# A change to a kernel

A Trainium2 kernel in raw Bass. Each change is traced through the code before it is run; then its result is given, and at the end why.

## The inputs

From the reference program:

~~~python
D_MODEL = 2048
BATCH = 1
SEQ = 256
DEPTH = 2
DEC_BATCH = 1
DEC_SEQ = 32
PAST_LEN = 256
CHUNK = 64
N_MIXERS = 2
N_LRU_LAYERS = (DEPTH + 1) // 2
N_POOL_LAYERS = DEPTH // 2
D_RNN = D_MODEL
LRU_HEADS = 8
LRU_BLOCK = D_RNN // LRU_HEADS
CONV_WIDTH = 4
LRU_C = 8.0
POOL_WINDOWS = (2, 4, 8, 16)
POOL_GROUPS = 4
POOL_GROUP_DIM = D_MODEL // POOL_GROUPS
POOL_STATE = max(POOL_WINDOWS) - 1
MOE_GROUPS = 4
MOE_EXPERTS_PER_GROUP = 4
N_EXPERTS = MOE_GROUPS * MOE_EXPERTS_PER_GROUP
MOE_TOP_K = 2
D_EXPERT = 512
DEEPNORM_ALPHA = (2.0 * DEPTH) ** 0.25
DEEPNORM_BETA = (8.0 * DEPTH) ** -0.25
LN_EPS = 1e-5
kernel_name = "hawk_pool_hmoe_stream_step"
F32 = jnp.float32
~~~

The reference program's inputs, by name, type and shape:

~~~text
x_prompt: float32 [1, 256, 2048]
x_sample: float32 [1, 32, 2048]
state_lru_h: float32 [1, 1, 2048]
state_lru_conv: float32 [1, 1, 3, 2048]
state_pool: float32 [1, 1, 15, 2048]
lru_w_in: float32 [1, 2048, 4096]
lru_conv_w: float32 [1, 4, 2048]
lru_conv_b: float32 [1, 2048]
lru_w_a: float32 [1, 8, 256, 256]
lru_b_a: float32 [1, 8, 256]
lru_w_x: float32 [1, 8, 256, 256]
lru_b_x: float32 [1, 8, 256]
lru_lambda: float32 [1, 2048]
lru_w_out: float32 [1, 2048, 2048]
pool_w: float32 [1, 4, 512, 512]
pool_scale: float32 [1, 2048]
ln_g: float32 [2, 2, 2048]
ln_b: float32 [2, 2, 2048]
moe_router_g_w: float32 [2, 2048, 4]
moe_router_g_b: float32 [2, 4]
moe_router_e_w: float32 [2, 2048, 16]
moe_router_e_b: float32 [2, 16]
moe_w_gate_up: float32 [2, 16, 2048, 1024]
moe_w_down: float32 [2, 16, 512, 2048]
~~~

## The kernel

This version passes the check below. Parts that the changes do not touch are left out, as marked.

~~~python
import numpy as np
import concourse.bass as bass
from concourse import mybir
from contextlib import ExitStack
F32 = mybir.dt.float32
F32R = mybir.dt.float32r
I32 = mybir.dt.int32
ALU = mybir.AluOpType
ACT = mybir.ActivationFunctionType
AX = mybir.AxisListType
D = 2048
KD = D // 128
TP, TS = 256, 32
T = TP + TS
TILES = [(0, 128), (128, 128), (256, 32)]
HEADS = 8
CW = 4
TG = TP + TS + CW - 1
SEAM = TP + CW - 2
UX = TG + CW - 1
NG, NE = 4, 4
FE = 512
KF = FE // 128
W = 96
MORE = T // (W + 1)
PW = 15
PT = TS + PW
ALPHA = 4.0 ** 0.25
EPS = 1e-5
NSLOT, SLOT = 6, 4096
SLOT0 = 4
C_OUT = 3 * HEADS
N_OUT = 8
C_MOE0 = C_OUT + N_OUT
PER_WIN = 24
DN_WIN = 8
C_POOL = C_MOE0 + NG * PER_WIN
C_MOE1 = C_POOL + NG
DONE_MOE0 = C_MOE0
DONE_POOL = DONE_MOE0 + NG * DN_WIN
DONE_MOE1 = DONE_POOL + NG
NPART, PART = 4, 512
PARTS_CHUNK = SLOT // PART
PARTS_GU = 4 * PARTS_CHUNK
PARTS_WIN = NE * PARTS_GU
WINDOW_ORDER = [("gu", 0), ("gu", 1), ("dn", 0), ("gu", 2), ("dn", 1), ("gu", 3), ("dn", 2), ("dn", 3)]
KINDS = [kind for kind, e in WINDOW_ORDER for _ in range(4 if kind == "gu" else 2)]
WINDOW_POS = {we: sum(4 if k == "gu" else 2 for k, _ in WINDOW_ORDER[:i]) for i, we in enumerate(WINDOW_ORDER)}
V_CW, V_CB, V_BA, V_BX, V_LAM, V_LNG, V_LNB, V_SCALE, V_H0, V_CONV0 = 0, 4, 5, 6, 7, 8, 12, 16, 17, 18
def slot_of(n):
    return (n + SLOT0) % NSLOT
def dmas_of(n):
    return 2 if n < C_OUT and n % 3 == 2 else 1
def ready_at(n):
    return 16 * sum(dmas_of(m) for m in range(n % NSLOT, n + 1, NSLOT))
LRU_LINKS = 28
MOE_LINKS = 5
CREDIT = 16
class SelfOrder:
    def __init__(self, eng, sem):
        self.eng, self.sem, self.n, self.i, self.per = eng, sem, 0, None, 0
    def start(self, i, per):
        self.i, self.per, self.n = i, per, 0
    def __call__(self, ins):
        self.n += 1
        ins.then_inc(self.sem, 1)
        self.eng.wait_ge(self.sem, self.n if self.i is None else self.i * self.per + self.n)
    def check(self):
        assert self.n == self.per, (self.n, self.per)
def encoder_step(nc, A, O):
    ctx = ExitStack()
    with ctx:
        def sb(name, shape, dt=F32):
            return ctx.enter_context(nc.sbuf_tensor(name, shape, dt))
        def sem(name):
            return ctx.enter_context(nc.semaphore(name))
        ring = sb("ring", [128, NSLOT, SLOT])
        xT = sb("xT", [128, KD, T])
        z = xT
        xtok = sb("xtok", [128, 3, D])
        arena = sb("arena", [128, 4096])
        prmT = sb("prmT", [128, 24 * KD])
        wrT = sb("wrT", [128, 2, 20, KD])
        brow = sb("brow", [1, 2, 20])
# ... lines 85 to 87 left out
        before = sb("before", [128, 128])
# ... lines 89 to 99 left out
        tiny = sb("tiny", [128, 1])
        mark = sb("mark", [1, 32])
        uext = sb("uext", [128, 2, UX])
        sq = sb("sq", [128, 2, T])
        mean = sb("mean", [128, T])
        rstd = sb("rstd", [128, T])
        nmr = sb("nmr", [128, T])
# ... lines 107 to 124 left out
        ps = ctx.enter_context(nc.psum_tensor("ps", [128, 8, 512], F32))
        def carve(tensor, at, *shape):
            n = int(np.prod(shape))
            v = tensor[:, at:at + n]
            names = " ".join("abc"[:len(shape)])
            kw = {"abc"[i]: s for i, s in enumerate(shape[1:], 1)}
            return v.rearrange(f"p ({names}) -> p {names}", **kw) if len(shape) > 1 else v
        whi = sb("whi", [128, NPART, PART], F32R)
        wlo = sb("wlo", [128, NPART, PART], F32R)
        xhi = sb("xhi", [128, KD, W], F32R)
        xlo = sb("xlo", [128, KD, W], F32R)
        osb = carve(arena, 0, D)
        act = [carve(arena, 2048 + 384 * i, KF, W) for i in range(2)]
        th = carve(arena, 2816, FE)
        P = carve(arena, 3328, 3, W)
        S = carve(arena, 3616, T)
        gslot = carve(arena, 3904, NE)
        prow = carve(sq[:, :, :].rearrange("p a t -> p (a t)"), 0, 3, 128)
        xTf = xT[:, :, :].rearrange("p k t -> p (k t)")
        wbase = [arena, xTf]
        wrow = [(b[0:16, 0:512].rearrange("k (p g) -> k p g", g=4),
                 b[0:16, 512:2560].rearrange("k (p g) -> k p g", g=16)) for b in wbase]
        pstrow = arena[0:120, 2560:2816].rearrange("r (a p) -> r a p", a=2)
        prow_out = arena[0:PT, 0:D]
        UC, GG, GS, TR, TX, AA, TL = [carve(arena, i * 2 * TG, 2, TG) for i in range(7)]
        xtf = xtok[:, :, :].rearrange("p i d -> p (i d)")
        yT = carve(xtf, 0, KD, T)
        PX = PW + TP + PW + TS
# ... lines 153 to 157 left out
        ring_ready = [sem(f"ring_ready{i}") for i in range(NSLOT)]
        chunks_done = sem("chunks_done")
        hi_ready, lo_ready, parts_used = sem("hi_ready"), sem("lo_ready"), sem("parts_used")
# ... lines 161 to 184 left out
        two = range(2)
# ... lines 186 to 192 left out
        aux_full = [sem(f"aux_full{i}") for i in two]
        aux_act = [sem(f"aux_act{i}") for i in two]
        aux_dve = [sem(f"aux_dve{i}") for i in two]
        th_ready = [sem(f"th_ready{i}") for i in two]
        gated = [sem(f"gated{i}") for i in two]
        xhi_ready = [sem(f"xhi_ready{i}") for i in two]
        o_act = [sem(f"o_act{i}") for i in two]
        o_dve = [sem(f"o_dve{i}") for i in two]
        vmoe = [sem(f"vmoe{i}") for i in two]
# ... lines 202 to 212 left out
        def ring_at(n):
            return ring[:, slot_of(n), :]
        block = ctx.enter_context(nc.Block())
        @block.sync
        def _(eng):
# ... lines 218 to 221 left out
            def lru_head(h, hh, it):
                for j in range(3):
# ... lines 224 to 233 left out
                    else:
# ... lines 235 to 237 left out
                        for a, w in enumerate((w_a, w_x)):
                            src = w[bass.ds(h * (256 * 256), 256 * 256)]\
                                .rearrange("(k p j) -> p k j", k=2, p=128)
                            eng.dma_start(dst[:, a * 512:(a + 1) * 512].rearrange("p (k j) -> p k j", k=2), src)\
                               .then_inc(ring_ready[slot_of(n)], 16)
            for hh in range(2):
                lru_head(hh, hh, None)
# ... lines 245 to 248 left out
            for i in range(N_OUT):
                n = C_OUT + i
                eng.wait_ge(chunks_done, n - NSLOT + 1)
                eng.dma_start(ring_at(n).rearrange("p (k c) -> p k c", c=256), w_out[:, :, i * 256:(i + 1) * 256])\
                   .then_inc(ring_ready[slot_of(n)], 16)
            def window_loads(l, group, seq, base, first=False):
                def snap(v):
                    return v if isinstance(v, int) else eng.snap(v)
                n = base
                done = DONE_MOE0 if l == 0 else DONE_MOE1
                for kind, e in WINDOW_ORDER:
                    for c in range(4 if kind == "gu" else 2):
                        w, per_expert, k = (gu_w[l], D * 2 * FE, 4) if kind == "gu" else (dn_w[l], FE * D, 2)
                        at = snap(group * (NE * per_expert) + (e * per_expert + c * 128 * SLOT))
                        p = n - base
                        last = (p - NSLOT) % PER_WIN
                        before_w = 0 if p >= NSLOT else 1
                        upto = KINDS[:last + 1]
                        dn_need = snap(seq * DN_WIN + (done + upto.count("dn") - before_w * DN_WIN))
                        lo_need = snap(seq * PARTS_WIN + (l * NG * PARTS_WIN + CREDIT + PARTS_CHUNK *
                                           (upto.count("gu") - before_w * KINDS.count("gu"))))
                        if first and before_w:
                            eng.wait_ge(chunks_done, snap(seq * DN_WIN + (done - NSLOT + 1 + p)))
                        elif KINDS[last] == "dn":
                            eng.wait_ge(chunks_done, dn_need)
                        else:
                            eng.wait_ge(lo_ready, lo_need)
                        src = w[bass.ds(at, 128 * SLOT)].rearrange("(k p f) -> p k f", k=k, p=128)
                        dst = ring_at(n).rearrange("p (k f) -> p k f", k=k)
                        eng.dma_start(dst, src).then_inc(ring_ready[slot_of(n)], 16)
                        n += 1
            extra = 0
            for l, base in enumerate((C_MOE0, C_MOE1)):
                if l == 1:
                    for g in range(NG):
                        n = C_POOL + g
                        if g < 2:
                            lo_need = eng.snap(extra * PARTS_WIN + (CREDIT + NG * PARTS_WIN - (1 - g) * PARTS_CHUNK))
                            eng.wait_ge(lo_ready, lo_need)
                        else:
                            need = eng.snap(extra * DN_WIN + (DONE_POOL - 4 + (g - 1)))
                            eng.wait_ge(chunks_done, need)
                        eng.dma_start(ring_at(n)[:, 0:2048].rearrange("p (k j) -> p k j", k=4), pool_w[g])\
                           .then_inc(ring_ready[slot_of(n)], 16)
                window_loads(l, 0, extra, base, first=True)
                with eng.Fori(1, NG) as w:
# ... lines 295 to 328 left out
        def _(eng):
# ... lines 330 to 337 left out
            def rows(v, src):
                r0, q = (v % 8) * KD, v // 8
                eng.dma_start(prow[r0:r0 + src.shape[0], q, :], src).then_inc(prm_in, 16)
# ... lines 341 to 414 left out
            def layer_norm(n, vec):
                for k in range(KD):
                    if n in (0, 2):
                        eng.wait_ge(z_ready[n], k + 1)
                    elif k == 0:
                        eng.wait_ge(zall[n], 1)
                    if k >= 2:
                        eng.wait_ge(sq_used[n], k - 1)
                    eng.activation(sq[:, k % 2, :], z[:, k, :], ACT.Square).then_inc(sq_ready[n], 1)
                eng.wait_ge(var_ready[n], 1)
                eng.activation(rstd[:, :], rstd[:, :], ACT.Sqrt).then_inc(std_ready[n], 1)
                for k in range(KD):
                    if k % 4 == 0:
                        eng.wait_ge(norm_q[n], k // 4 + 1)
                    g, b = (V_LNG + vec) * KD + k, (V_LNB + vec) * KD + k
                    eng.activation(xT[:, k, :], z[:, k, :], ACT.Identity, scale=prmT[:, g:g + 1],
                                   bias=prmT[:, b:b + 1]).then_inc(x_ready[n], 1)
            def moe(l):
# ... lines 433 to 438 left out
                if l == 0:
                    eng.wait_ge(cstT_full, 1)
                    eng.activation(cstT[:, :], ps[:, 2, 0:128], ACT.Copy).then_inc(cstT_ready, 1)
                    eng.wait_ge(cstT_ready, 1)
                    dst = [O["lru_conv_prompt"][0, 0, k] for k in range(3)] + [O["lru_conv_sample"][0, 0, k] for k in range(3)]
# ... lines 444 to 446 left out
                eng.wait_ge(route_ready[l], 1)
                n_win = eng.value_load(route_i[0:1, l, 0:1], min_val=NG, max_val=NG + MORE)
                base = C_MOE0 if l == 0 else C_MOE1
                done = DONE_MOE0 if l == 0 else DONE_MOE1
                with eng.Fori(0, n_win) as w:
                    seq = w if l == 0 else w + act_extra[0]
                    def high_parts(e, part):
                        n0 = base + WINDOW_POS["gu", e]
                        for q in part:
                            n, at = n0 + q // PARTS_CHUNK, q % PARTS_CHUNK
                            if at == 0:
                                eng.wait_ge(ring_ready[slot_of(n)], seq * 64 + ready_at(n))
                            eng.wait_ge(parts_used, seq * PARTS_WIN + ((l * NG + 0) * PARTS_WIN + e * PARTS_GU + q + 1))
                            eng.activation(whi[:, q % NPART, :], ring_at(n)[:, at * PART:(at + 1) * PART], ACT.Copy)\
                               .then_inc(hi_ready, 1)
                    def transposed(e):
                        eng.wait_ge(aux_full[l], w * 26 + (7 + e))
                        eng.activation(act[e % 2][:, :, :].rearrange("p f w -> p (f w)"), ps[:, 6 + e % 2, 0:KF * W],
                                       ACT.Copy).then_inc(aux_act[l], 1)
                    high_parts(0, range(NPART))
                    eng.wait_ge(aux_full[l], w * 26 + 1)
                    eng.activation(S[0:W, :], ps[0:W, 6, 0:T], ACT.Copy).then_inc(aux_act[l], 1)
                    eng.wait_ge(aux_full[l], w * 26 + 2)
                    eng.activation(gslot[0:W, :], ps[0:W, 7, 0:NE], ACT.Copy, scale=0.5).then_inc(aux_act[l], 1)
                    for q in range(4):
                        eng.wait_ge(aux_full[l], w * 26 + (3 + q))
                        eng.activation(xhi[:, 4 * q:4 * q + 4, :],
                                       ps[:, 6 + q % 2, 0:4 * W].rearrange("p (k w) -> p k w", k=4), ACT.Copy)\
                           .then_inc(xhi_ready[l], 1)
                    for e in range(NE):
                        high_parts(e, range(NPART if e == 0 else 0, PARTS_GU))
                        if e >= 1:
                            transposed(e - 1)
                        eng.wait_ge(parts_used, seq * PARTS_WIN + (l * NG * PARTS_WIN + NPART + (e + 1) * PARTS_GU))
                        eng.activation(th[0:W, :], ps[0:W, 0, :], ACT.Tanh, scale=0.5).then_inc(th_ready[l], 1)
                    transposed(3)
                    eng.wait_ge(chunks_done, seq * DN_WIN + (done + DN_WIN))
                    for b in range(2):
                        last = eng.activation(osb[0:W, b * 512:(b + 1) * 512], ps[0:W, 2 + b, :], ACT.Copy)
                    last.then_inc(o_act[l], 1)
                if l == 0:
                    act_extra.append(eng.snap(n_win - NG))
# ... lines 489 to 506 left out
        def _(eng):
# ... lines 508 to 585 left out
            def layer_norm(n):
                for k in range(KD):
                    eng.wait_ge(sq_ready[n], k + 1)
                    mm(ps[:, 6, 0:T], onesd[:, :], sq[:, k % 2, :], start=(k == 0), stop=(k == KD - 1))\
                        .then_inc(sq_used[n], 1)
                eng.wait_ge(zsum_ready[n], 1)
                mm(ps[:, 7, 0:T], onesd[:, :], zsum[:, :], start=True, stop=True).then_inc(stat_done[n], 1)
            def moe(l):
# ... lines 594 to 620 left out
                n_win = eng.value_load(route_i[0:1, l, 0:1], min_val=NG, max_val=NG + MORE)
                with eng.Fori(0, n_win) as w:
                    seq = w if l == 0 else w + pe_extra[0]
                    def gate_up(e, chunks):
                        if chunks[0] == 0:
                            eng.wait_ge(gated[l], w * 4 + (e + 1))
                        for c in chunks:
                            if e == 0:
                                eng.wait_ge(aux_dve[l], w * 20 + (3 + c))
                            for q in range(c * PARTS_CHUNK, (c + 1) * PARTS_CHUNK):
                                k, half, buf = q // 2, q % 2, q % NPART
                                eng.wait_ge(lo_ready, seq * PARTS_WIN + (l * NG * PARTS_WIN + CREDIT + e * PARTS_GU + q + 1))
                                o = ps[0:W, half, :]
                                mm(o, xhi[:, k, :], whi[:, buf, :], start=(k == 0), stop=False)
                                mm(o, xlo[:, k, :], whi[:, buf, :], start=False, stop=False)
                                mm(o, xhi[:, k, :], wlo[:, buf, :], start=False, stop=(k == KD - 1))\
                                    .then_inc(parts_used, 1)
                    def transpose_act(e):
                        eng.wait_ge(gated[l], w * 4 + (e + 2))
                        if e < 2:
                            eng.wait_ge(aux_dve[l], w * 20 + (5 + e))
                        else:
                            eng.wait_ge(aux_act[l], w * 6 + (1 + e))
                        for f in range(KF):
                            last = nc.tensor.transpose(ps[:, 6 + e % 2, f * W:(f + 1) * W],
                                                       th[0:W, f * 128:(f + 1) * 128], ident[0:W, 0:W])
                        last.then_inc(aux_full[l], 1)
                    def down(e, chunks):
                        if chunks[0] == 0:
                            eng.wait_ge(aux_act[l], w * 6 + (3 + e))
                            if e == 0:
                                eng.wait_ge(o_act[l], w + 1)
                                eng.wait_ge(o_dve[l], w + 1)
                        for c in chunks:
                            n = base + WINDOW_POS["dn", e] + c
                            eng.wait_ge(ring_ready[slot_of(n)], seq * 64 + ready_at(n))
                            wv = ring_at(n).rearrange("p (k f) -> p k f", k=2)
                            for kk in range(2):
                                for j in range(4):
                                    last = mm(ps[0:W, 2 + j, :], act[e % 2][:, 2 * c + kk, :],
                                              wv[:, kk, j * 512:(j + 1) * 512],
                                              start=(e == 0 and c == 0 and kk == 0),
                                              stop=(e == 3 and c == 1 and kk == 1))
                            last.then_inc(chunks_done, 1)
                    eng.wait_ge(P_ready[l], w + 1)
                    eng.wait_ge(aux_dve[l], w * 20 + 1)
                    for i, (t0, m) in enumerate(TILES):
                        last = nc.tensor.transpose(ps[0:W, 6, t0:t0 + m], P[0:m, i, :], ident[0:m, 0:m])
                    last.then_inc(aux_full[l], 1)
                    eng.wait_ge(aux_dve[l], w * 20 + 2)
                    for i in range(3):
                        last = mm(ps[0:W, 7, 0:NE], P[:, i, :], gate4[:, i, :], start=(i == 0), stop=(i == 2))
                    last.then_inc(aux_full[l], 1)
                    for q in range(4):
                        if q < 2:
                            eng.wait_ge(aux_act[l], w * 6 + (1 + q))
                        else:
                            eng.wait_ge(aux_dve[l], w * 20 + (1 + q))
                        for b in range(4):
                            k = 4 * q + b
                            for i in range(3):
                                last = mm(ps[:, 6 + q % 2, b * W:(b + 1) * W], xtok[:, i, k * 128:(k + 1) * 128],
                                          P[:, i, :], start=(i == 0), stop=(i == 2))
                        last.then_inc(aux_full[l], 1)
                    gate_up(0, range(4))
                    for e in range(3):
                        gate_up(e + 1, range(3))
                        transpose_act(e)
                        gate_up(e + 1, range(3, 4))
                        if e < 2:
                            down(e, range(2))
                    down(2, range(1))
                    transpose_act(3)
                    down(2, range(1, 2))
                    down(3, range(2))
                    eng.wait_ge(o_act[l], w + 2)
                    eng.wait_ge(o_dve[l], w + 2)
                    for j in range(KD):
                        if j < 2:
                            eng.wait_ge(aux_act[l], w * 6 + (5 + j))
                        else:
                            eng.wait_ge(aux_dve[l], w * 20 + (5 + j))
                        mm(ps[:, 6 + j % 2, 0:T], osb[0:W, j * 128:(j + 1) * 128], S[0:W, :], start=True, stop=True)\
                            .then_inc(aux_full[l], 1)
                if l == 0:
                    pe_extra.append(eng.snap(n_win - NG))
# ... lines 707 to 735 left out
        def _(eng):
            V = nc.vector
            link = SelfOrder(eng, vself)
            TS_, TT_, STT = V.tensor_scalar, V.tensor_tensor, V.scalar_tensor_tensor
# ... lines 740 to 754 left out
            def signal(s, n=1):
                marks.append(0)
                c = len(marks)
                V.memset(mark[0:1, c:c + 1], 0.0).then_inc(s, n)
# ... lines 759 to 803 left out
                    def prm(v, b):
                        return prmT[:, bass.ds(h * 2 + (b + v * KD), 1)]
# ... lines 806 to 850 left out
            def layer_norm(n):
                V.tensor_reduce(zsum[:, :], z[:, :, :].rearrange("p k t -> p t k"), AX.X, ALU.add)\
                    .then_inc(zsum_ready[n], 1)
                eng.wait_ge(stat_done[n], 1)
                link(V.tensor_copy(mean[:, :], ps[:, 7, 0:T]))
                link(TT_(nmr[:, :], mean[:, :], mean[:, :], ALU.mult))
                link(STT(nmr[:, :], ps[:, 6, 0:T], EPS, nmr[:, :], ALU.add, ALU.subtract))
                TS_(rstd[:, :], nmr[:, :], EPS * 0.5, None, ALU.max).then_inc(var_ready[n], 1)
                eng.wait_ge(std_ready[n], 1)
                link(V.reciprocal(rstd[:, :], rstd[:, :]))
                link(STT(nmr[:, :], mean[:, :], -1.0, rstd[:, :], ALU.mult, ALU.mult))
                for q in range(4):
                    zq = z[:, 4 * q:4 * q + 4, :]
                    link(TT_(zq, zq, rstd[:, :].unsqueeze(1).to_broadcast([128, 4, T]), ALU.mult))
                    TT_(zq, zq, nmr[:, :].unsqueeze(1).to_broadcast([128, 4, T]), ALU.add).then_inc(norm_q[n], 1)
            def bc(v, n):
                return v.to_broadcast([128, 3, n])
            def first_max(out, v, m, tmp, tmp1):
                link(V.tensor_reduce(m[:, :, 0], v[:, :, :], AX.X, ALU.max))
                link(TT_(tmp[:, :, :], v[:, :, :], bc(m[:, :, :], 4), ALU.is_equal))
                fw = firstw[:, :].unsqueeze(1).to_broadcast([128, 3, 4])
                link(TT_(tmp[:, :, :], tmp[:, :, :], fw, ALU.mult))
                link(V.tensor_reduce(tmp1[:, :, 0], tmp[:, :, :], AX.X, ALU.max))
                link(TT_(out[:, :, :], tmp[:, :, :], bc(tmp1[:, :, :], 4), ALU.is_equal))
            def moe(l):
# ... lines 876 to 945 left out
                def one_hot():
                    for i in range(3):
                        ins = TS_(P[:, i, :], iota_f[:, 0:W], slotno[:, i, :], None, ALU.is_equal)
                    return ins.then_inc(P_ready[l], 1)
                one_hot()
                eng.wait_ge(ax_ready[l], KD)
                eng.wait_ge(route_ready[l], 1)
                n_win = eng.value_load(route_i[0:1, l, 0:1], min_val=NG, max_val=NG + MORE)
                base = C_MOE0 if l == 0 else C_MOE1
                done = DONE_MOE0 if l == 0 else DONE_MOE1
                with eng.Fori(0, n_win) as w:
                    seq = w if l == 0 else w + dve_extra[0]
                    lk = SelfOrder(eng, vmoe[l])
                    lk.start(w, MOE_LINKS)
                    def low_parts(e, part):
                        n0 = base + WINDOW_POS["gu", e]
                        for q in part:
                            n, at = n0 + q // PARTS_CHUNK, q % PARTS_CHUNK
                            eng.wait_ge(hi_ready, seq * PARTS_WIN + (l * NG * PARTS_WIN + e * PARTS_GU + q + 1))
                            TT_(wlo[:, q % NPART, :], ring_at(n)[:, at * PART:(at + 1) * PART],
                                whi[:, q % NPART, :].bitcast(F32), ALU.subtract).then_inc(lo_ready, 1)
                    low_parts(0, range(NPART))
                    for q in range(4):
                        eng.wait_ge(xhi_ready[l], w * 4 + (q + 1))
                        TT_(xlo[:, 4 * q:4 * q + 4, :], ps[:, 6 + q % 2, 0:4 * W].rearrange("p (k w) -> p k w", k=4),
                            xhi[:, 4 * q:4 * q + 4, :].bitcast(F32), ALU.subtract).then_inc(aux_dve[l], 1)
                    for e in range(NE):
                        low_parts(e, range(NPART if e == 0 else 0, PARTS_GU))
                        eng.wait_ge(th_ready[l], w * 4 + (e + 1))
                        lk(STT(th[0:W, :], th[0:W, :], 1.0, ps[0:W, 0, :], ALU.add, ALU.mult))
                        if e == 0:
                            eng.wait_ge(aux_act[l], w * 6 + 2)
                        STT(th[0:W, :], th[0:W, :], gslot[0:W, e:e + 1], ps[0:W, 1, :], ALU.mult, ALU.mult)\
                            .then_inc(gated[l], 1)
                    lk(TS_(slotno[:, :, :], slotno[:, :, :], -float(W), None, ALU.add))
                    one_hot()
                    eng.wait_ge(P_ready[l], w + 2)
                    eng.wait_ge(chunks_done, seq * DN_WIN + (done + DN_WIN))
                    for b in range(2, 4):
                        ins = V.tensor_copy(osb[0:W, b * 512:(b + 1) * 512], ps[0:W, 2 + b, :])
                    ins.then_inc(o_dve[l], 1)
                    for j in range(KD):
                        eng.wait_ge(aux_full[l], w * 26 + (11 + j))
                        TT_(z[:, j, :], z[:, j, :], ps[:, 6 + j % 2, 0:T], ALU.add).then_inc(aux_dve[l], 1)
                    lk.check()
                signal(zall[1 + 2 * l], 1)
                eng.wait_ge(zall[1 + 2 * l], 1)
                if l == 0:
                    dve_extra.append(eng.snap(n_win - NG))
            def pool_add(g, extra):
                eng.wait_ge(pst_full, g + 1)
                link(TS_(z[:, 4 * g:4 * g + 4, :], xT[:, 4 * g:4 * g + 4, :], ALPHA, None, ALU.mult))
                eng.wait_ge(chunks_done, extra * DN_WIN + (DONE_POOL + g + 1))
                for b in range(4):
                    k = 4 * g + b
                    c = V_SCALE * KD + k
                    STT(z[:, k, :], ps[:, b, 0:T], prmT[:, c:c + 1], z[:, k, :], ALU.mult, ALU.add)\
                        .then_inc(z_ready[2], 1)
# ... lines 1004 to 1010 left out
            for g in range(NG):
# ... lines 1012 to 1032 left out
                    .then_inc(pool_diff, 1)
                eng.wait_ge(pool_diff, g + 1)
                if g >= 1:
                    pool_add(g - 1, dve_extra[0])
            pool_add(NG - 1, dve_extra[0])
            eng.wait_ge(z_ready[2], KD)
            layer_norm(2)
            link(V.memset(xtok[:, 2, :], 0.0))
# ... lines 1041 to 1043 left out
_INS = ["x_prompt", "x_sample", "state_lru_h", "state_lru_conv", "state_pool", "lru_w_in", "lru_conv_w", "lru_conv_b",
        "lru_w_a", "lru_b_a", "lru_w_x", "lru_b_x", "lru_lambda", "lru_w_out", "pool_w", "pool_scale", "ln_g", "ln_b",
        "moe_router_g_w", "moe_router_g_b", "moe_router_e_w", "moe_router_e_b", "moe_w_gate_up", "moe_w_down"]
_OUTS = [("y_prompt", (1, TP, D)), ("y_sample", (1, TS, D)), ("lru_h_prompt", (1, 1, D)),
         ("lru_conv_prompt", (1, 1, CW - 1, D)), ("pool_prompt", (1, 1, PW, D)), ("lru_h_sample", (1, 1, D)),
         ("lru_conv_sample", (1, 1, CW - 1, D)), ("pool_sample", (1, 1, PW, D))]
def kernel(**inputs):
    import concourse.bacc as bacc
    from concourse.bass_utils import run_bass_kernel_spmd as run
    nc = bacc.Bacc("TRN2", target_bir_lowering=False, num_devices=1)
    arrays = {f"in_{name}": np.ascontiguousarray(inputs[name]) for name in _INS}
    A = {name: nc.dram_tensor(f"in_{name}", arrays[f"in_{name}"].shape, F32, kind="ExternalInput").ap() for name in _INS}
    O = {name: nc.dram_tensor(f"out_{name}", shape, F32, kind="ExternalOutput").ap() for name, shape in _OUTS}
    encoder_step(nc, A, O)
    r = run(nc, [arrays], core_ids=[0])
    return tuple(r.results[0][f"out_{name}"] for name, _ in _OUTS)
~~~

## The check

Each version is built for the chip and then run in the instruction-level simulator with its race detector on. The run must end, and the outputs must be finite and agree with the reference within bounds. A version can fail by a data race, a semaphore race, a deadlock, NaN or inf, wrong values, a read of memory that it has not written, or a refusal by the build. The simulator fills memory that was never written with NaN and refuses most reads of bytes that still belong to an earlier tile. The race detector takes semaphore waits and drains, with what follows from them, as order. Queue order serves between TensorE's matmuls and transposes, except in the row-tile case below; on another engine it does not order a compute instruction's write after an earlier compute instruction's read, whatever the distance. It also counts as data races, when nothing orders them, two engines on one PSUM bank and 32-partition quadrant, reads included; two matmuls from different row tiles of one tiling mode into one bank and quadrant; and two Pool instructions in which different Q7 cores both read or both write the same 16 partitions, the cores being counted from each operand's start partition. A wait on an engine's compute instruction covers its earlier compute instructions. Most reads of SBUF or PSUM bytes last written under another tensor's name are refused, padding included.

## Change 1, to the kernel above

~~~diff
--- before.py
+++ after.py
@@ -33,19 +33,21 @@
 N_OUT = 8
 C_MOE0 = C_OUT + N_OUT
 PER_WIN = 24
-DN_WIN = 8
 C_POOL = C_MOE0 + NG * PER_WIN
 C_MOE1 = C_POOL + NG
-DONE_MOE0 = C_MOE0
-DONE_POOL = DONE_MOE0 + NG * DN_WIN
-DONE_MOE1 = DONE_POOL + NG
 NPART, PART = 4, 512
 PARTS_CHUNK = SLOT // PART
-PARTS_GU = 4 * PARTS_CHUNK
-PARTS_WIN = NE * PARTS_GU
+PARTS_WIN = PER_WIN * PARTS_CHUNK
 WINDOW_ORDER = [("gu", 0), ("gu", 1), ("dn", 0), ("gu", 2), ("dn", 1), ("gu", 3), ("dn", 2), ("dn", 3)]
-KINDS = [kind for kind, e in WINDOW_ORDER for _ in range(4 if kind == "gu" else 2)]
-WINDOW_POS = {we: sum(4 if k == "gu" else 2 for k, _ in WINDOW_ORDER[:i]) for i, we in enumerate(WINDOW_ORDER)}
+CHUNKS_OF = {"gu": 4, "dn": 2}
+WINDOW_POS = {we: sum(CHUNKS_OF[k] for k, _ in WINDOW_ORDER[:i]) for i, we in enumerate(WINDOW_ORDER)}
+WINDOW_PARTS = [(kind, e, q) for kind, e in WINDOW_ORDER for q in range(CHUNKS_OF[kind] * PARTS_CHUNK)]
+GU_END = [(WINDOW_POS["gu", e] + CHUNKS_OF["gu"]) * PARTS_CHUNK for e in range(NE)]
+SILU_AT = {end + NPART - 1: e for e, end in enumerate(GU_END)}
+TRANSPOSE_AT = {end + PARTS_CHUNK: e for e, end in enumerate(GU_END)}
+ACT_AT = {end + PARTS_CHUNK + NPART - 1: e for e, end in enumerate(GU_END)}
+def gate_bank(e):
+    return 2 if e == 0 else 0
 V_CW, V_CB, V_BA, V_BX, V_LAM, V_LNG, V_LNB, V_SCALE, V_H0, V_CONV0 = 0, 4, 5, 6, 7, 8, 12, 16, 17, 18
 def slot_of(n):
     return (n + SLOT0) % NSLOT
@@ -78,7 +80,7 @@
         xT = sb("xT", [128, KD, T])
         z = xT
         xtok = sb("xtok", [128, 3, D])
-        arena = sb("arena", [128, 4096])
+        arena = sb("arena", [128, 12 * TG])
         prmT = sb("prmT", [128, 24 * KD])
         wrT = sb("wrT", [128, 2, 20, KD])
         brow = sb("brow", [1, 2, 20])
@@ -100,7 +102,8 @@
         tiny = sb("tiny", [128, 1])
         mark = sb("mark", [1, 32])
         uext = sb("uext", [128, 2, UX])
-        sq = sb("sq", [128, 2, T])
+        sqm = sb("sqm", [128, 2 * TG])
+        sq = sqm[:, 0:2 * T].rearrange("p (a t) -> p a t", a=2)
         mean = sb("mean", [128, T])
         rstd = sb("rstd", [128, T])
         nmr = sb("nmr", [128, T])
@@ -133,20 +136,22 @@
         wlo = sb("wlo", [128, NPART, PART], F32R)
         xhi = sb("xhi", [128, KD, W], F32R)
         xlo = sb("xlo", [128, KD, W], F32R)
+        acthi = sb("acthi", [128, 2, KF * W], F32R)
+        actlo = sb("actlo", [128, 2, KF * W], F32R)
         osb = carve(arena, 0, D)
-        act = [carve(arena, 2048 + 384 * i, KF, W) for i in range(2)]
-        th = carve(arena, 2816, FE)
-        P = carve(arena, 3328, 3, W)
-        S = carve(arena, 3616, T)
-        gslot = carve(arena, 3904, NE)
-        prow = carve(sq[:, :, :].rearrange("p a t -> p (a t)"), 0, 3, 128)
+        th = carve(arena, 2048, FE)
+        P = carve(arena, 2560, 3, W)
+        S = carve(arena, 2848, T)
+        gslot = carve(arena, 3136, NE)
+        prow = carve(sqm, 0, 3, 128)
         xTf = xT[:, :, :].rearrange("p k t -> p (k t)")
         wbase = [arena, xTf]
         wrow = [(b[0:16, 0:512].rearrange("k (p g) -> k p g", g=4),
                  b[0:16, 512:2560].rearrange("k (p g) -> k p g", g=16)) for b in wbase]
         pstrow = arena[0:120, 2560:2816].rearrange("r (a p) -> r a p", a=2)
         prow_out = arena[0:PT, 0:D]
-        UC, GG, GS, TR, TX, AA, TL = [carve(arena, i * 2 * TG, 2, TG) for i in range(7)]
+        UC, GG, GS, TR, TX, AA = [carve(arena, i * 2 * TG, 2, TG) for i in range(6)]
+        TL = carve(sqm, 0, 2, TG)
         xtf = xtok[:, :, :].rearrange("p i d -> p (i d)")
         yT = carve(xtf, 0, KD, T)
         PX = PW + TP + PW + TS
@@ -195,6 +200,7 @@
         aux_dve = [sem(f"aux_dve{i}") for i in two]
         th_ready = [sem(f"th_ready{i}") for i in two]
         gated = [sem(f"gated{i}") for i in two]
+        actlo_ready = [sem(f"actlo_ready{i}") for i in two]
         xhi_ready = [sem(f"xhi_ready{i}") for i in two]
         o_act = [sem(f"o_act{i}") for i in two]
         o_dve = [sem(f"o_dve{i}") for i in two]
@@ -251,28 +257,23 @@
                 eng.wait_ge(chunks_done, n - NSLOT + 1)
                 eng.dma_start(ring_at(n).rearrange("p (k c) -> p k c", c=256), w_out[:, :, i * 256:(i + 1) * 256])\
                    .then_inc(ring_ready[slot_of(n)], 16)
+            def parts_before(l, p):
+                return CREDIT + l * NG * PARTS_WIN + p * PARTS_CHUNK
             def window_loads(l, group, seq, base, first=False):
                 def snap(v):
                     return v if isinstance(v, int) else eng.snap(v)
                 n = base
-                done = DONE_MOE0 if l == 0 else DONE_MOE1
                 for kind, e in WINDOW_ORDER:
-                    for c in range(4 if kind == "gu" else 2):
+                    for c in range(CHUNKS_OF[kind]):
                         w, per_expert, k = (gu_w[l], D * 2 * FE, 4) if kind == "gu" else (dn_w[l], FE * D, 2)
                         at = snap(group * (NE * per_expert) + (e * per_expert + c * 128 * SLOT))
                         p = n - base
-                        last = (p - NSLOT) % PER_WIN
-                        before_w = 0 if p >= NSLOT else 1
-                        upto = KINDS[:last + 1]
-                        dn_need = snap(seq * DN_WIN + (done + upto.count("dn") - before_w * DN_WIN))
-                        lo_need = snap(seq * PARTS_WIN + (l * NG * PARTS_WIN + CREDIT + PARTS_CHUNK *
-                                           (upto.count("gu") - before_w * KINDS.count("gu"))))
-                        if first and before_w:
-                            eng.wait_ge(chunks_done, snap(seq * DN_WIN + (done - NSLOT + 1 + p)))
-                        elif KINDS[last] == "dn":
-                            eng.wait_ge(chunks_done, dn_need)
+                        if first and l == 0 and p < NSLOT:
+                            eng.wait_ge(chunks_done, n - NSLOT + 1)
+                        elif first and 2 <= p < NSLOT:
+                            eng.wait_ge(chunks_done, C_MOE0 + (p - 1))
                         else:
-                            eng.wait_ge(lo_ready, lo_need)
+                            eng.wait_ge(lo_ready, snap(seq * PARTS_WIN + parts_before(l, p - NSLOT + 1)))
                         src = w[bass.ds(at, 128 * SLOT)].rearrange("(k p f) -> p k f", k=k, p=128)
                         dst = ring_at(n).rearrange("p (k f) -> p k f", k=k)
                         eng.dma_start(dst, src).then_inc(ring_ready[slot_of(n)], 16)
@@ -282,12 +283,8 @@
                 if l == 1:
                     for g in range(NG):
                         n = C_POOL + g
-                        if g < 2:
-                            lo_need = eng.snap(extra * PARTS_WIN + (CREDIT + NG * PARTS_WIN - (1 - g) * PARTS_CHUNK))
-                            eng.wait_ge(lo_ready, lo_need)
-                        else:
-                            need = eng.snap(extra * DN_WIN + (DONE_POOL - 4 + (g - 1)))
-                            eng.wait_ge(chunks_done, need)
+                        need = eng.snap(extra * PARTS_WIN + parts_before(1, g - NSLOT + 1))
+                        eng.wait_ge(lo_ready, need)
                         eng.dma_start(ring_at(n)[:, 0:2048].rearrange("p (k j) -> p k j", k=4), pool_w[g])\
                            .then_inc(ring_ready[slot_of(n)], 16)
                 window_loads(l, 0, extra, base, first=True)
@@ -447,23 +444,18 @@
                 eng.wait_ge(route_ready[l], 1)
                 n_win = eng.value_load(route_i[0:1, l, 0:1], min_val=NG, max_val=NG + MORE)
                 base = C_MOE0 if l == 0 else C_MOE1
-                done = DONE_MOE0 if l == 0 else DONE_MOE1
                 with eng.Fori(0, n_win) as w:
                     seq = w if l == 0 else w + act_extra[0]
-                    def high_parts(e, part):
-                        n0 = base + WINDOW_POS["gu", e]
-                        for q in part:
-                            n, at = n0 + q // PARTS_CHUNK, q % PARTS_CHUNK
-                            if at == 0:
-                                eng.wait_ge(ring_ready[slot_of(n)], seq * 64 + ready_at(n))
-                            eng.wait_ge(parts_used, seq * PARTS_WIN + ((l * NG + 0) * PARTS_WIN + e * PARTS_GU + q + 1))
-                            eng.activation(whi[:, q % NPART, :], ring_at(n)[:, at * PART:(at + 1) * PART], ACT.Copy)\
-                               .then_inc(hi_ready, 1)
-                    def transposed(e):
-                        eng.wait_ge(aux_full[l], w * 26 + (7 + e))
-                        eng.activation(act[e % 2][:, :, :].rearrange("p f w -> p (f w)"), ps[:, 6 + e % 2, 0:KF * W],
-                                       ACT.Copy).then_inc(aux_act[l], 1)
-                    high_parts(0, range(NPART))
+                    parts0 = l * NG * PARTS_WIN + NPART
+                    def high_part(i):
+                        n, at = base + i // PARTS_CHUNK, i % PARTS_CHUNK
+                        if at == 0:
+                            eng.wait_ge(ring_ready[slot_of(n)], seq * 64 + ready_at(n))
+                        eng.wait_ge(parts_used, seq * PARTS_WIN + (parts0 - NPART + i + 1))
+                        eng.activation(whi[:, i % NPART, :], ring_at(n)[:, at * PART:(at + 1) * PART], ACT.Copy)\
+                           .then_inc(hi_ready, 1)
+                    for i in range(NPART):
+                        high_part(i)
                     eng.wait_ge(aux_full[l], w * 26 + 1)
                     eng.activation(S[0:W, :], ps[0:W, 6, 0:T], ACT.Copy).then_inc(aux_act[l], 1)
                     eng.wait_ge(aux_full[l], w * 26 + 2)
@@ -473,14 +465,19 @@
                         eng.activation(xhi[:, 4 * q:4 * q + 4, :],
                                        ps[:, 6 + q % 2, 0:4 * W].rearrange("p (k w) -> p k w", k=4), ACT.Copy)\
                            .then_inc(xhi_ready[l], 1)
-                    for e in range(NE):
-                        high_parts(e, range(NPART if e == 0 else 0, PARTS_GU))
-                        if e >= 1:
-                            transposed(e - 1)
-                        eng.wait_ge(parts_used, seq * PARTS_WIN + (l * NG * PARTS_WIN + NPART + (e + 1) * PARTS_GU))
-                        eng.activation(th[0:W, :], ps[0:W, 0, :], ACT.Tanh, scale=0.5).then_inc(th_ready[l], 1)
-                    transposed(3)
-                    eng.wait_ge(chunks_done, seq * DN_WIN + (done + DN_WIN))
+                    for i in range(NPART, PARTS_WIN):
+                        if i in SILU_AT:
+                            e = SILU_AT[i]
+                            eng.wait_ge(parts_used, seq * PARTS_WIN + (parts0 + GU_END[e]))
+                            eng.activation(th[0:W, :], ps[0:W, gate_bank(e), :], ACT.Tanh, scale=0.5)\
+                               .then_inc(th_ready[l], 1)
+                        if i in ACT_AT:
+                            e = ACT_AT[i]
+                            eng.wait_ge(aux_full[l], w * 26 + (7 + e))
+                            eng.activation(acthi[:, e % 2, :], ps[:, 6 + e % 2, 0:KF * W], ACT.Copy)\
+                               .then_inc(aux_act[l], 1)
+                        high_part(i)
+                    eng.wait_ge(parts_used, seq * PARTS_WIN + (parts0 + PARTS_WIN))
                     for b in range(2):
                         last = eng.activation(osb[0:W, b * 512:(b + 1) * 512], ps[0:W, 2 + b, :], ACT.Copy)
                     last.then_inc(o_act[l], 1)
@@ -621,47 +618,16 @@
                 n_win = eng.value_load(route_i[0:1, l, 0:1], min_val=NG, max_val=NG + MORE)
                 with eng.Fori(0, n_win) as w:
                     seq = w if l == 0 else w + pe_extra[0]
-                    def gate_up(e, chunks):
-                        if chunks[0] == 0:
-                            eng.wait_ge(gated[l], w * 4 + (e + 1))
-                        for c in chunks:
-                            if e == 0:
-                                eng.wait_ge(aux_dve[l], w * 20 + (3 + c))
-                            for q in range(c * PARTS_CHUNK, (c + 1) * PARTS_CHUNK):
-                                k, half, buf = q // 2, q % 2, q % NPART
-                                eng.wait_ge(lo_ready, seq * PARTS_WIN + (l * NG * PARTS_WIN + CREDIT + e * PARTS_GU + q + 1))
-                                o = ps[0:W, half, :]
-                                mm(o, xhi[:, k, :], whi[:, buf, :], start=(k == 0), stop=False)
-                                mm(o, xlo[:, k, :], whi[:, buf, :], start=False, stop=False)
-                                mm(o, xhi[:, k, :], wlo[:, buf, :], start=False, stop=(k == KD - 1))\
-                                    .then_inc(parts_used, 1)
                     def transpose_act(e):
                         eng.wait_ge(gated[l], w * 4 + (e + 2))
                         if e < 2:
                             eng.wait_ge(aux_dve[l], w * 20 + (5 + e))
                         else:
-                            eng.wait_ge(aux_act[l], w * 6 + (1 + e))
+                            eng.wait_ge(actlo_ready[l], w * 4 + (e - 1))
                         for f in range(KF):
                             last = nc.tensor.transpose(ps[:, 6 + e % 2, f * W:(f + 1) * W],
                                                        th[0:W, f * 128:(f + 1) * 128], ident[0:W, 0:W])
                         last.then_inc(aux_full[l], 1)
-                    def down(e, chunks):
-                        if chunks[0] == 0:
-                            eng.wait_ge(aux_act[l], w * 6 + (3 + e))
-                            if e == 0:
-                                eng.wait_ge(o_act[l], w + 1)
-                                eng.wait_ge(o_dve[l], w + 1)
-                        for c in chunks:
-                            n = base + WINDOW_POS["dn", e] + c
-                            eng.wait_ge(ring_ready[slot_of(n)], seq * 64 + ready_at(n))
-                            wv = ring_at(n).rearrange("p (k f) -> p k f", k=2)
-                            for kk in range(2):
-                                for j in range(4):
-                                    last = mm(ps[0:W, 2 + j, :], act[e % 2][:, 2 * c + kk, :],
-                                              wv[:, kk, j * 512:(j + 1) * 512],
-                                              start=(e == 0 and c == 0 and kk == 0),
-                                              stop=(e == 3 and c == 1 and kk == 1))
-                            last.then_inc(chunks_done, 1)
                     eng.wait_ge(P_ready[l], w + 1)
                     eng.wait_ge(aux_dve[l], w * 20 + 1)
                     for i, (t0, m) in enumerate(TILES):
@@ -682,22 +648,37 @@
                                 last = mm(ps[:, 6 + q % 2, b * W:(b + 1) * W], xtok[:, i, k * 128:(k + 1) * 128],
                                           P[:, i, :], start=(i == 0), stop=(i == 2))
                         last.then_inc(aux_full[l], 1)
-                    gate_up(0, range(4))
-                    for e in range(3):
-                        gate_up(e + 1, range(3))
-                        transpose_act(e)
-                        gate_up(e + 1, range(3, 4))
-                        if e < 2:
-                            down(e, range(2))
-                    down(2, range(1))
-                    transpose_act(3)
-                    down(2, range(1, 2))
-                    down(3, range(2))
+                    for i, (kind, e, q) in enumerate(WINDOW_PARTS):
+                        if i in TRANSPOSE_AT:
+                            transpose_act(TRANSPOSE_AT[i])
+                        if kind == "gu":
+                            k, half = q // 2, q % 2
+                            o = ps[0:W, gate_bank(e) + half, :]
+                            hi, lo = xhi[:, k, :], xlo[:, k, :]
+                            start, stop = k == 0, k == KD - 1
+                            if e == 0 and q == 0:
+                                eng.wait_ge(o_act[l], w + 1)
+                                eng.wait_ge(o_dve[l], w + 1)
+                            elif q == 0:
+                                eng.wait_ge(gated[l], w * 4 + (1 if e == 1 else e + 1))
+                            if e == 0 and q % 8 == 0:
+                                eng.wait_ge(aux_dve[l], w * 20 + (3 + q // 8))
+                        else:
+                            f, j = q // 4, q % 4
+                            o = ps[0:W, 2 + j, :]
+                            hi, lo = (a[:, e % 2, f * W:(f + 1) * W] for a in (acthi, actlo))
+                            start, stop = e == 0 and f == 0, e == NE - 1 and f == KF - 1
+                            if q == 0:
+                                eng.wait_ge(actlo_ready[l], w * 4 + (e + 1))
+                        eng.wait_ge(lo_ready, seq * PARTS_WIN + (l * NG * PARTS_WIN + CREDIT + i + 1))
+                        mm(o, hi, whi[:, i % NPART, :], start=start, stop=False)
+                        mm(o, lo, whi[:, i % NPART, :], start=False, stop=False)
+                        mm(o, hi, wlo[:, i % NPART, :], start=False, stop=stop).then_inc(parts_used, 1)
                     eng.wait_ge(o_act[l], w + 2)
                     eng.wait_ge(o_dve[l], w + 2)
                     for j in range(KD):
                         if j < 2:
-                            eng.wait_ge(aux_act[l], w * 6 + (5 + j))
+                            eng.wait_ge(actlo_ready[l], w * 4 + (3 + j))
                         else:
                             eng.wait_ge(aux_dve[l], w * 20 + (5 + j))
                         mm(ps[:, 6 + j % 2, 0:T], osb[0:W, j * 128:(j + 1) * 128], S[0:W, :], start=True, stop=True)\
@@ -952,35 +933,41 @@
                 eng.wait_ge(route_ready[l], 1)
                 n_win = eng.value_load(route_i[0:1, l, 0:1], min_val=NG, max_val=NG + MORE)
                 base = C_MOE0 if l == 0 else C_MOE1
-                done = DONE_MOE0 if l == 0 else DONE_MOE1
                 with eng.Fori(0, n_win) as w:
                     seq = w if l == 0 else w + dve_extra[0]
                     lk = SelfOrder(eng, vmoe[l])
                     lk.start(w, MOE_LINKS)
-                    def low_parts(e, part):
-                        n0 = base + WINDOW_POS["gu", e]
-                        for q in part:
-                            n, at = n0 + q // PARTS_CHUNK, q % PARTS_CHUNK
-                            eng.wait_ge(hi_ready, seq * PARTS_WIN + (l * NG * PARTS_WIN + e * PARTS_GU + q + 1))
-                            TT_(wlo[:, q % NPART, :], ring_at(n)[:, at * PART:(at + 1) * PART],
-                                whi[:, q % NPART, :].bitcast(F32), ALU.subtract).then_inc(lo_ready, 1)
-                    low_parts(0, range(NPART))
+                    def low_part(i):
+                        n, at = base + i // PARTS_CHUNK, i % PARTS_CHUNK
+                        eng.wait_ge(hi_ready, seq * PARTS_WIN + (l * NG * PARTS_WIN + i + 1))
+                        TT_(wlo[:, i % NPART, :], ring_at(n)[:, at * PART:(at + 1) * PART],
+                            whi[:, i % NPART, :].bitcast(F32), ALU.subtract).then_inc(lo_ready, 1)
+                    for i in range(NPART):
+                        low_part(i)
                     for q in range(4):
                         eng.wait_ge(xhi_ready[l], w * 4 + (q + 1))
                         TT_(xlo[:, 4 * q:4 * q + 4, :], ps[:, 6 + q % 2, 0:4 * W].rearrange("p (k w) -> p k w", k=4),
                             xhi[:, 4 * q:4 * q + 4, :].bitcast(F32), ALU.subtract).then_inc(aux_dve[l], 1)
-                    for e in range(NE):
-                        low_parts(e, range(NPART if e == 0 else 0, PARTS_GU))
-                        eng.wait_ge(th_ready[l], w * 4 + (e + 1))
-                        lk(STT(th[0:W, :], th[0:W, :], 1.0, ps[0:W, 0, :], ALU.add, ALU.mult))
-                        if e == 0:
-                            eng.wait_ge(aux_act[l], w * 6 + 2)
-                        STT(th[0:W, :], th[0:W, :], gslot[0:W, e:e + 1], ps[0:W, 1, :], ALU.mult, ALU.mult)\
-                            .then_inc(gated[l], 1)
+                    for i in range(NPART, PARTS_WIN):
+                        if i in SILU_AT:
+                            e = SILU_AT[i]
+                            hg, hv = ps[0:W, gate_bank(e), :], ps[0:W, gate_bank(e) + 1, :]
+                            eng.wait_ge(th_ready[l], w * 4 + (e + 1))
+                            lk(STT(th[0:W, :], th[0:W, :], 1.0, hg, ALU.add, ALU.mult))
+                            if e == 0:
+                                eng.wait_ge(aux_act[l], w * 6 + 2)
+                            STT(th[0:W, :], th[0:W, :], gslot[0:W, e:e + 1], hv, ALU.mult, ALU.mult)\
+                                .then_inc(gated[l], 1)
+                        if i in ACT_AT:
+                            e = ACT_AT[i]
+                            eng.wait_ge(aux_act[l], w * 6 + (3 + e))
+                            TT_(actlo[:, e % 2, :], ps[:, 6 + e % 2, 0:KF * W], acthi[:, e % 2, :].bitcast(F32),
+                                ALU.subtract).then_inc(actlo_ready[l], 1)
+                        low_part(i)
                     lk(TS_(slotno[:, :, :], slotno[:, :, :], -float(W), None, ALU.add))
                     one_hot()
                     eng.wait_ge(P_ready[l], w + 2)
-                    eng.wait_ge(chunks_done, seq * DN_WIN + (done + DN_WIN))
+                    eng.wait_ge(parts_used, seq * PARTS_WIN + (l * NG * PARTS_WIN + NPART + PARTS_WIN))
                     for b in range(2, 4):
                         ins = V.tensor_copy(osb[0:W, b * 512:(b + 1) * 512], ps[0:W, 2 + b, :])
                     ins.then_inc(o_dve[l], 1)
@@ -992,10 +979,10 @@
                 eng.wait_ge(zall[1 + 2 * l], 1)
                 if l == 0:
                     dve_extra.append(eng.snap(n_win - NG))
-            def pool_add(g, extra):
+            def pool_add(g):
                 eng.wait_ge(pst_full, g + 1)
                 link(TS_(z[:, 4 * g:4 * g + 4, :], xT[:, 4 * g:4 * g + 4, :], ALPHA, None, ALU.mult))
-                eng.wait_ge(chunks_done, extra * DN_WIN + (DONE_POOL + g + 1))
+                eng.wait_ge(chunks_done, C_MOE0 + g + 1)
                 for b in range(4):
                     k = 4 * g + b
                     c = V_SCALE * KD + k
@@ -1033,8 +1020,8 @@
                     .then_inc(pool_diff, 1)
                 eng.wait_ge(pool_diff, g + 1)
                 if g >= 1:
-                    pool_add(g - 1, dve_extra[0])
-            pool_add(NG - 1, dve_extra[0])
+                    pool_add(g - 1)
+            pool_add(NG - 1)
             eng.wait_ge(z_ready[2], KD)
             layer_norm(2)
             link(V.memset(xtok[:, 2, :], 0.0))
~~~

### Trace

1. Hunks in order.
   - Constants: DN_WIN, the DONE_* values and KINDS go. PARTS_WIN becomes 24*8 = 192. WINDOW_PARTS, GU_END, SILU_AT, TRANSPOSE_AT, ACT_AT and gate_bank are new.
   - `arena` shrinks from 4096 to 12*291 = 3492 columns. `sq` becomes a view of `sqm` [128, 582].
   - `acthi`/`actlo` (F32R) are new. th, P, S and gslot move, and TL moves into sqm.
   - New semaphores `actlo_ready`.
   - sync: ring waits now use `lo_ready` through `parts_before`. Pool loads likewise.
   - ACT, PE and DVE window loops run over 192 parts, down chunks included. The gate of expert 0 moves to banks 2 and 3.
   - `pool_add` waits for `C_MOE0 + g + 1`.

2. Tables by hand. Order in parts: gu0 0-31, gu1 32-63, dn0 64-79, gu2 80-111, dn1 112-127, gu3 128-159, dn2 160-175, dn3 176-191, 192 in all. GU_END = 32, 64, 112, 160. SILU_AT = 35, 67, 115, 163; TRANSPOSE_AT = 40, 72, 120, 168; ACT_AT = 43, 75, 123, 171. Each expert's act is made before its dn begins (43<64, 75<112, 123<160, 171<176).

3. Layout. gslot ends at 3140, AA at 3492, both inside the arena. sq takes 576 of 582 columns, TL 582, prow 384. Is TL ordered against prow and sq? sq is first squared in layer_norm(0) after `z_ready[0]`, and prow fills prmT. The exact readers of TL and prow lie in left-out lines, so this stays unsettled. P now covers 2560-2848 and so pstrow; its load and reads are left out too. Space: +6144 for acthi/actlo, +24 for sqm, -2416 for arena, net +3752 bytes. The printed tensors reach about 204 KB of about 212,800 bytes, and the rest cannot be formed.

4. Could PE, ACT and DVE deadlock around expert 0? ACT at i=35 waits for 32 parts used plus credit. PE needs lo parts 0-31, already given. PE continues with parts 32-34 in banks 0 and 1, and DVE gates at its own i=35 after `th_ready`. PE at 40 waits `gated` w*4+2, which comes from that STT. ACT at 43 waits `aux_full` w*26+7, sent by that transpose. DVE at 43 waits `aux_act` w*6+3. Each wait points backwards, and the same holds at 67-75, 115-123 and 163-171.

5. PSUM banks. Gate 0 writes banks 2 and 3 after `o_act[l], w + 1` and `o_dve[l], w + 1`, so the previous window's output is out. The cstT read of bank 2 on ACT precedes ACT's high parts, and gate 0 waits `lo_ready`, which follows `hi_ready`; a wait on an engine's compute instruction covers its earlier compute instructions. dn0 starts bank 2 at part 64 after `actlo_ready` w*4+1, behind the DVE reads of banks 2 and 3. For e=1 the wait `gated` w*4+1 is the previous window's fourth gating plus the credit; e=2 waits +3, e=3 waits +4. The Trainium skill's rule that two engines may not access one bank and quadrant at the same time is kept here. Banks 6 and 7: transposes 2 and 3 wait `actlo_ready` +1 and +2, and the final adds +3 and +4. These close.

6. acthi reuse: expert 2 writes acthi[:,0] on ACT at i=123, after high_part(122) waited for 119 parts used net of credit. dn0 ended at 79. actlo is written behind `aux_act`, so it is ordered as well. F32R output from a subtract and from a Copy is the form that xlo and xhi already have. `lk` is called 4+1 = 5 times, equal to MOE_LINKS.

7. Ring reuse, moe 0. Chunk p replaces chunk p-6, so `parts_before(l, p - NSLOT + 1)` asks for (p-5)*8 low parts. At p=6 this is 8 parts: chunk 0 done. In the next window p=0 asks for -40, that is 152 of the previous 192: chunk 18 consumed, the right one. The first window with l=0 and p<6 waits `chunks_done`, n-5. DVE's low part follows ACT's high part, so lo_ready covers both readers.

8. Ring reuse, pool. Chunk C_POOL+g replaces window chunk 18+g of the last moe-0 window. It needs (19+g)*8 parts, i.e. end-(5-g)*8. `parts_before(1, g - NSLOT + 1)` gives end-40, -32, -24, -16 for g=0..3. Exact: after g=3 the sync engine knows 176 of 192.

9. Ring reuse, start of moe 1. C_MOE1 = C_POOL+4, so p=0 is placed in the slot of C_MOE1-6 = C_POOL-2, chunk 22 of the last moe-0 window (dn3, parts 176-183). p=1 replaces chunk 23 (parts 184-191). Which wait do they take? `first and l == 0` is false, and `elif first and 2 <= p < NSLOT` is false for p=0 and 1. They fall to `parts_before(l, p - NSLOT + 1)` with seq=extra: p=0 asks for end-40 and p=1 for end-32. The needed values are end-8 and end-0. The four pool chunks between the windows are not in this formula.

10. Does an earlier wait make up for it? On the sync queue the strongest preceding one is end-16 from pool g=3, meaning low parts 0-175 are done. The removed branch waited `chunks_done` for `done - NSLOT + 1 + p`, at p=0 DONE_POOL-1, the seventh down chunk; that wait went with it. For p=2 the wait `C_MOE0 + 1` is pool chunk 0 and is correct, but it comes after p=0 and p=1 have been issued. Between the pool loads and `window_loads(l, 0, extra, base, first=True)` no line is left out.

11. Consequence. The DMA for p=0 may write its slot while ACT's `high_part(176..183)` and DVE's `low_part` still read it; ACT is at most a few parts ahead because `parts_used` paces it with NPART=4. For p=1 even more of chunk 23, parts 184-191, is unread. Nothing orders these reads with the write: end-16 says nothing of parts 176-191. The two DMAs into that slot also increment the same `ring_ready`, and ACT's wait for chunk 22 is not proved earlier than the new increment, so a semaphore complaint is a lesser possibility. In time ACT passes that wait soon after, while the new load is still under way.

12. Pool counts: `chunks_done` now stops counting down chunks, so pool g gives C_MOE0+g+1, matching `pool_add` and the waits for p=2..5. p=6 and later of moe 1 wait for (p-5)*8 parts of its own window, correct.

13. Weighing. The engine loops and PSUM order close on printed lines. The missing order on the first two moe-1 chunks holds on every schedule as a lack of order, whether or not bytes are harmed. The semaphore overlap on the same slot ranks second, and wrong values would come only from a late read. The forecast is a data race on the ring slots of chunks 22 and 23 at the passage from moe 0 to moe 1.

Verdict before the run: it fails with a data race (chance of passing: 6 in 100).

### Result

The version failed with a data race.

~~~text
RaceCondition: Single-core race (core 0)
WRITE(ring) without proper synchronization with prior op READ(ring) which is DVE instruction #1244, but this WRITE is only synchronized with DVE instructions through #1243. The current op is SDMA packets on HWDGE queue of SP (qSPDynamicHW) engines 0,1,2,3,4,5,6,7,8,9,10,11,12,13,14,15 (#143 on engine 0).
Prior Instruction I-8813 : DVE TensorTensor wait:S[hi_ready]>=R[DVE_tmp_8810] out=[dt.float32r@wlo_set:[[2048, 128], [1, 512]]] in=[dt.float32@ring_set+16384:[[24576, 128], [1, 512]], dt.float32@whi_set:[[2048, 128], [1, 512]]] op=AluOpType.subtract  update:S[lo_ready]++1
Current Instruction I-643 :  SP DMACopy wait:S[lo_ready]>=R[SP_tmp_626] out=[dt.float32@ring_set+16384:[[24576, 128], [1024, 4], [1, 1024]]] in=[dt.float32@in_moe_w_gate_up_set+33554432:[[1024, 128], [131072, 4], [1, 1024]]] queue=qSPDynamicHW mode=Copy oob_is_err=True cce_op=AluOpType.bypass single_packet=False ant_dge_precooked=True  update:S[ring_ready4]+=16
~~~

## Trying a fix

Steps 9 to 11 found this. SP's write at ring+16384 with ring_ready4 is moe 1's p=0 load, whose source 33554432 starts layer 1. DVE #1244 reads part 176 of chunk 22; #1243 is part 175, the end-16 bound. The repair supplies end-8 and end.

~~~diff
--- before.py
+++ after.py
@@ -274,5 +274,6 @@
                             eng.wait_ge(chunks_done, C_MOE0 + (p - 1))
                         else:
-                            eng.wait_ge(lo_ready, snap(seq * PARTS_WIN + parts_before(l, p - NSLOT + 1)))
+                            between = NG if first and p < 2 else 0
+                            eng.wait_ge(lo_ready, snap(seq * PARTS_WIN + parts_before(l, p - NSLOT + 1 + between)))
                         src = w[bass.ds(at, 128 * SLOT)].rearrange("(k p f) -> p k f", k=k, p=128)
                         dst = ring_at(n).rearrange("p (k f) -> p k f", k=k)
~~~

For p=0 and p=1 the bound becomes parts_before(1, p - 1), end-8 and end, which covers parts 176-183 and 184-191 with ACT's reads and ring wait behind them. DVE produces those parts from chunks already loaded, so no cycle arises. Later loads keep their values. The remaining risk is a hidden fault in the pool or moe 1, likely from pstrow now overlapping P, whose load is left out; that weighs moderately. Chance of passing: 80 in 100.

The patched version ran through, but was refused by a rule of the check.

~~~text
negative_wait: it waits on a semaphore against a negative constant, or a register that may be negative, for which a chip waits for ever: leave such a wait out: ['SP_tmp_626', 'SP_tmp_630', 'SP_tmp_634']
~~~

### A second try, on top of the first

The first try's race is gone: the version ran through, and a fault that it hid now shows. SP_tmp_626 already held the first message's p=0 wait, end-40, the value of pool g=0; a shared register is likely. SP_tmp_630 and SP_tmp_634 are then likely pool g=1 and g=2. Their constants are 784-40=744, 752 and 760; g=3 has 768 and is not named. Exactly these three turn negative if `extra` may be -4 by the bounds in a left-out line, since 4*192=768. The change set this off: the old g=0 and g=1 used 776 and 784, and later g used chunks_done. The repair must keep every pool constant at 768 or more. Waiting for g=3's bound throughout does so and only strengthens order. Other printed waits stay nonnegative at -4, p=0 and p=1 with 776 and 784 included.

~~~diff
--- before.py
+++ after.py
@@ -285,5 +285,5 @@
                     for g in range(NG):
                         n = C_POOL + g
-                        need = eng.snap(extra * PARTS_WIN + parts_before(1, g - NSLOT + 1))
+                        need = eng.snap(extra * PARTS_WIN + parts_before(1, NG - NSLOT))
                         eng.wait_ge(lo_ready, need)
                         eng.dma_start(ring_at(n)[:, 0:2048].rearrange("p (k j) -> p k j", k=4), pool_w[g])\
~~~

All four pool loads now wait for 784-16=768 plus the extra windows, the bound that g=3 already had without complaint. It covers chunks 18 to 21, so each reader stays ordered. Low parts 0-175 need only chunks already loaded and nothing from the pool, so no cycle arises. A later pool load alters no count. The doubt left is that the register bounds are inferred from a left-out line. Chance of passing: 91 in 100.

The patched version passed the check.

The run confirms that the refusal is gone; the patched version was not run on a chip. The first patch cures the race. The second adds more order than the readers need: pool g=0 to g=2 give up issuing their loads up to three chunks earlier. It rests on a guess at left-out lines. "The repair must keep every pool constant at 768 or more" is too strong: bounding `extra` from below, likely at its left-out definition, is another place. The second try's "776 and 784" for the old g=0 and g=1 is wrong as well: with the old PARTS_WIN of 128 they were 520 and 528, which at `extra` = -4 give 8 and 16, so they too stayed nonnegative. The version with the first patch ran through, so the second patch answers a bound that the check refuses, not a wait that was seen to hang.

## Why change 1 failed

The rule comes from the message and the check: a DMA may overwrite bytes that compute instructions read only after a wait or an explicit drain, with what follows from them, covers the last of those reads. In the first kernel `first and before_w` protected the first two moe-1 loads by `chunks_done`.

A chip could be harmed too. The Trainium skill's DMA page has semaphore waits on the issuing sequencer only, so the load may overwrite weights still unread by ACT and DVE (not run).

The second fault has another rule, from the check's refusal: a register that a wait compares with must not be one that may be negative, since a chip would wait for ever on a negative value. The lowest value that the check takes it to have counts, whatever the run yields. On the printed engines `n_win - NG` is at least 0, because `value_load` has `min_val=NG`; the sync engine's `extra` is computed in left-out lines. Before the change, every wait built on `extra` had a constant large enough to stay nonnegative at -4.

The trace in hindsight. The forecast of a data race was right, and steps 9 and 10 decided it. Step 11 has one loose phrase, "For p=1 even more of chunk 23": it holds only in time, since chunk 23 is read later; in order, after end-16 all eight parts of chunk 22 and all eight of chunk 23 are uncovered, the same number. Its possible semaphore overlap was not reported before the run stopped; the patched version lacks it, because `lo_ready` at end-8 follows ACT's wait for chunk 22. Step 8 worked out the pool bounds as order only and did not ask whether their registers could be negative by their bounds, the refusal that the first try met. Step 3 left the readers of TL, prow and pstrow, and the space total, to unprinted lines; the patched version leaves those lines unchanged, so its pass settles them for this check only.

To carry over. When ring-reuse waits are rewritten as a formula over one stream's position, recompute at each change of stream which chunk last held the slot, counting the chunks loaded in between, and compare the wait with that chunk's last read. Then check that each count stays nonnegative at the lowest value its registers may take by their bounds.
